# A change to a kernel

A Trainium2 kernel in Tile. Each change is traced through the code before it is run; then its result is given, and at the end why.

## The inputs

From the reference program:

~~~python
D_MODEL = 2048
BATCH = 1
SEQ = 256
DEPTH = 2
EPS = 1e-6
N_EVEN = (DEPTH + 1) // 2
N_ODD = DEPTH // 2
D_CONV = D_MODEL // 2
D_POOL = D_MODEL - D_CONV
CONV_WIDTH = 31
POOL_WINDOWS = (2, 4, 8, 16)
POOL_GROUPS = len(POOL_WINDOWS)
POOL_GROUP_DIM = D_POOL // POOL_GROUPS
D_IN = 2 * D_CONV + D_POOL
FOURIER_GROUPS = 8
FOURIER_GROUP_DIM = D_MODEL // FOURIER_GROUPS
D_FF = 4 * D_MODEL
PLE_DIM = 256
kernel_name = "hybrid_conv_pool_fourier_encoder"
_drawn_inputs = setup_inputs
def setup_inputs(seed: int = 0) -> dict:
    key = jax.random.key(seed)
    ks = iter(jax.random.split(key, 32))
    def w(shape, fan_in):
        return jax.random.normal(next(ks), shape, jnp.float32) * (fan_in ** -0.5)
    def gain(shape):
        return 1.0 + 0.1 * jax.random.normal(next(ks), shape, jnp.float32)
    def small(shape):
        return 0.02 * jax.random.normal(next(ks), shape, jnp.float32)
    return {
        "x": jax.random.normal(next(ks), (BATCH, SEQ, D_MODEL), jnp.float32),
        "p": jax.random.normal(next(ks), (DEPTH, BATCH, SEQ, PLE_DIM), jnp.float32),
        "ev_norm": gain((N_EVEN, D_MODEL)),
        "ev_w_in": w((N_EVEN, D_MODEL, D_IN), D_MODEL),
        "ev_conv_w": w((N_EVEN, CONV_WIDTH, D_CONV), CONV_WIDTH),
        "ev_conv_b": small((N_EVEN, D_CONV)),
        "ev_ln_g": gain((N_EVEN, D_CONV)),
        "ev_ln_b": small((N_EVEN, D_CONV)),
        "ev_pool_w": w((N_EVEN, POOL_GROUPS, POOL_GROUP_DIM, POOL_GROUP_DIM), POOL_GROUP_DIM),
        "ev_pool_scale": gain((N_EVEN, D_POOL)),
        "ev_w_out": w((N_EVEN, D_CONV + D_POOL, D_MODEL), D_CONV + D_POOL),
        "od_norm": gain((N_ODD, D_MODEL)),
        "od_w_out": w((N_ODD, D_MODEL, D_MODEL), D_MODEL),
        "mlp_norm": gain((DEPTH, D_MODEL)),
        "mlp_w1": w((DEPTH, D_MODEL, D_FF), D_MODEL),
        "mlp_w2": w((DEPTH, D_FF, D_MODEL), D_FF),
        "ple_norm": gain((DEPTH, D_MODEL)),
        "ple_w_gate": w((DEPTH, D_MODEL, D_MODEL), D_MODEL),
        "ple_w_proj": w((DEPTH, PLE_DIM, D_MODEL), PLE_DIM),
        "final_norm": gain((D_MODEL,)),
    }
def setup_inputs(seed=0):
    import zlib
    import numpy as np
    out = dict(_drawn_inputs(seed))
    spreads = {}
    factors = {'ev_conv_b': 4.056, 'ev_ln_b': 7.707, 'ple_norm': 3.903}
    for name, (base, spread) in spreads.items():
        noise = np.random.default_rng([zlib.crc32(name.encode()), seed]).standard_normal(out[name].shape)
        drawn = base * np.exp(spread * noise) if base else spread * noise
        out[name] = __import__('jax').numpy.asarray(drawn.astype(out[name].dtype))
    for name, factor in factors.items():
        out[name] = (out[name] * factor).astype(out[name].dtype)
    return out
~~~

## The kernel

This version passes the check below. Parts that the changes do not touch are left out, as marked.

~~~python
import math
from contextlib import ExitStack
import numpy as np
import concourse.bass as bass
import concourse.tile as tile
from concourse import mybir
from concourse.masks import make_identity
from concourse._compat import with_exitstack
F32 = mybir.dt.float32
F32R = mybir.dt.float32r
I32 = mybir.dt.int32
AF = mybir.ActivationFunctionType
ALU = mybir.AluOpType
AX = mybir.AxisListType
P = 128
D = 2048
S = 256
DC = 1024
FF = 8192
TAPS = 31
HALF = 15
EPS = 1e-6
LAYERS = 2
PAD = S + 2 * HALF
SE = S + 2
# ... lines 26 to 31 stand in the diff
PASSES_W_STAYS = ((0, 0), (0, 1), (1, 0))
class Weights:
    def __init__(self, nc, raw_pool, hl_pool, split_ahead, load_ahead):
        self.nc, self.raw_pool, self.hl_pool = nc, raw_pool, hl_pool
        self.split_ahead, self.load_ahead = split_ahead, load_ahead
        self.srcs, self.todo, self.raw, self.ready, self.last = [], [], {}, {}, {}
        self.loaded = self.split = self.used = 0
        self.hold = 10 ** 6
        self.raws = RAW_BUFS - 1
# ... lines 41 to 66 stand in the diff
        w = cols // pieces
        for i in range(pieces):
            self.nc.sync.dma_start(out=t[:, i * w:(i + 1) * w], in_=src[:, i * w:(i + 1) * w])
            if i == 0 and after_first:
                after_first()
        self.raw[self.loaded] = t
# ... lines 73 to 92 stand in the diff
            del self.raw[r]
# ... lines 94 to 100 stand in the diff
        more = True
        while more:
            more = False
            if self.loaded < to_load and len(self.raw) < self.raws:
                self.load()
                more = True
            if self.split < to_split and self.loaded >= self.sources_of(self.split):
                self.divide()
                more = True
    def next(self):
        self.run_ahead()
        self.used += 1
        return self.ready.pop(self.used - 1)
@with_exitstack
def encoder(ctx: ExitStack, tc: tile.TileContext, a, out: bass.AP):
    nc = tc.nc
    const = ctx.enter_context(tc.tile_pool(name="const", bufs=1))
    raw_pool = ctx.enter_context(tc.tile_pool(name="raw_pool", bufs=RAW_BUFS))
    hl_pool = ctx.enter_context(tc.tile_pool(name="hl_pool", bufs=4))
    act_pool = ctx.enter_context(tc.tile_pool(name="act_pool", bufs=10))
    work = ctx.enter_context(tc.tile_pool(name="work", bufs=2))
    small = ctx.enter_context(tc.tile_pool(name="small", bufs=2))
    mm_pool = ctx.enter_context(tc.tile_pool(name="mm_pool", bufs=3, space=bass.MemoryType.PSUM))
    sm_pool = ctx.enter_context(tc.tile_pool(name="sm_pool", bufs=2, space=bass.MemoryType.PSUM))
    ws = Weights(nc, raw_pool, hl_pool, 3, 2)
    def add_in(j):
        for c in range(4):
            ws.add(a["w_in"][j, c], pieces=4 if j == 0 else 1, lo="vector" if j < 1 or j == 1 and c < 2 else "gpsimd")
    def add_out(n, cs, lo):
        for c in cs:
            ws.add(a["ev_w_out"][n, c], lo=lo)
    for j in (0, 1, 2, 4, 3):
        add_in(j)
    ws.add(a["pool_mean"][0], cols=1024, lo="gpsimd")
    add_in(5)
    ws.add(a["pool_w"][0], cols=1024, lo="gpsimd")
    ws.add(a["pool_mean"][1], cols=1024, lo="gpsimd")
    add_out(0, (2,), "gpsimd")
    ws.add(a["pool_w"][1], cols=1024, lo="gpsimd")
    add_out(2, (2, 3), "gpsimd")
    add_out(0, (3,), "gpsimd")
    add_out(1, (2, 3), "gpsimd")
    add_out(3, (2, 3), "vector")
    for n, c in ((0, 0), (1, 0), (0, 1), (1, 1), (2, 0), (2, 1), (3, 0), (3, 1)):
        add_out(n, (c,), "vector")
# ... lines 146 to 175 stand in the diff
    for n in range(4):
        for c in range(4):
            ws.add(a["od_w_out"][n, c])
    add_mlp(1)
    add_ple(1)
    x = const.tile([P, 2, D], F32, name="x")
    vT = const.tile([P, P + 8 * TAPS], F32, name="vT")
    cwT = vT[:, P:].rearrange("p (c k) -> p c k", c=8)
    warm = small.tile([P, 1], F32, name="warm", tag="warm", bufs=1)
    nc.gpsimd.memset(warm, 0.0)
    nc.scalar.activation(warm, warm, AF.Sigmoid)
    nc.sync.dma_start(out=vT, in_=a["vecs"])
    x_in = [act_pool.tile([P, 4, S], F32, tag="act", name=f"x_in{c}") for c in range(4)]
    def load_x(c, k):
        nc.sync.dma_start(out=x_in[c][:, k], in_=a["xT"][c, :, k])
    load_x(0, slice(0, 2))
    ws.load(lambda: load_x(0, slice(2, 4)))
    for c in range(1, 4):
        load_x(c, slice(0, 4))
        if c < 3:
            ws.load()
    ident = const.tile([P, P], F32, name="ident")
# ... lines 198 to 204 stand in the diff
        return tc.manual_schedule(engines={mybir.EngineType.Activation, mybir.EngineType.DVE})
    def put_off(f, steps=4):
        later.append([steps, f])
    def tick():
        for entry in later[:]:
            entry[0] -= 1
            if entry[0] <= 0:
                later.remove(entry)
                entry[1]()
    def act_tile(name):
        return act_pool.tile([P, 2, 4, S], F32R, tag="act", name=name)
    def divide_psum(dst, src, scale):
        hi, lo = dst
        nc.scalar.activation(hi, src, AF.Identity if scale is not None else AF.Copy,
                             scale=1.0 if scale is None else scale)
        if scale is None:
            nc.vector.tensor_tensor(lo, src, hi.bitcast(F32), ALU.subtract)
        else:
            nc.vector.scalar_tensor_tensor(lo, src, scale, hi.bitcast(F32), ALU.mult, ALU.subtract)
    def rsqrt(y, v, scale, shape, pool, tags):
        m = pool.tile(shape, F32, name="rs_m", tag=tags[0])
        nc.vector.tensor_scalar(m, v, scale, EPS, ALU.mult, ALU.add)
        nc.vector.tensor_single_scalar(y.bitcast(I32), m.bitcast(I32), 1, ALU.logical_shift_right)
        nc.vector.tensor_scalar(y.bitcast(I32), y.bitcast(I32), -1.0, RSQRT_MAGIC, ALU.mult, ALU.add)
        for _ in range(3):
            q = pool.tile(shape, F32, name="rs_q", tag=tags[1])
            nc.vector.scalar_tensor_tensor(q, y, -0.5, y, ALU.mult, ALU.mult)
            nc.vector.tensor_tensor(q, q, m, ALU.mult)
            nc.vector.scalar_tensor_tensor(y, q, 1.5, y, ALU.add, ALU.mult)
    class Norm:
        def __init__(self, name, row, parts=4):
            self.name, self.row = name, row
            self.ssq = small.tile([P, 2, parts], F32, name=f"ssq_{name}", tag="ssq")
            if parts > 4:
                nc.vector.memset(self.ssq, 0.0)
            self.rstd = small.tile([P, 2], F32, name=f"rstd_{name}", tag="rstd")
            self.xT = [None] * 4
        def squares(self, c, ts=(0, 1), cols=slice(0, 512), at=None):
            at = c if at is None else at
            for t in ts:
                junk = work.tile([P, 512], mybir.dt.bfloat16, name="junk", tag="junk", bufs=1)
                nc.scalar.activation(junk[:, cols], x[:, t, c * 512 + cols.start:c * 512 + cols.stop], AF.Square,
                                     accum_out=self.ssq[:, t, at:at + 1])
        def finish(self, ts=slice(0, 2)):
            n = ts.stop - ts.start
            tot = small.tile([P, n], F32, name=f"tot_{self.name}", tag="tot")
            nc.vector.tensor_reduce(tot, self.ssq[:, ts], AX.X, ALU.add)
            rsqrt(self.rstd[:, ts], tot, 1.0 / D, [P, n], small, ("rm", "rq"))
        def scale(self, c, src, hs=(0, 1)):
            if hs[0] == 0:
                self.xT[c] = act_tile(f"xT_{self.name}_{c}")
            xt = self.xT[c]
            for h in hs:
                s = src(h)
# ... lines 259 to 265 stand in the diff
                    k = 4 * c + 2 * h + j
# ... lines 267 to 276 stand in the diff
        return [ps[:, :512], ps[:, 512:]]
    def rows_product(ps, acts, kts, first, last, w=None, ts=(0, 1), cols=slice(0, 512)):
# ... lines 279 to 293 stand in the diff
        for w, act in pairs:
            for sw, sa in PASSES_W_STAYS:
                nc.tensor.matmul(out_ps, lhsT=w[sw], rhs=act[sa], start=bank_first and i == 0,
                                 stop=i == n - 1, skip_group_check=True)
                i += 1
    def add_to_x(ps, n, scale=None):
        for t in range(2):
            xs = x[:, t, n * 512:(n + 1) * 512]
            if scale is None:
                nc.vector.tensor_tensor(xs, ps[:, t * 512:(t + 1) * 512], xs, ALU.add)
            else:
                nc.vector.scalar_tensor_tensor(xs, ps[:, t * 512:(t + 1) * 512], scale[:, t:t + 1], xs,
                                               ALU.mult, ALU.add)
    def halves(tile_, *idx):
        return tuple(tile_[(slice(None), h) + idx] for h in range(2))
    norm = Norm("ev", R_EV)
    with in_order():
        for c in range(4):
            def x_part(h):
                return x_in[c][:, 2 * h:2 * h + 2]
            if c == 0:
                norm.scale(c, x_part, (0,))
                ws.divide(lambda: norm.scale(c, x_part, (1,)))
            else:
                norm.scale(c, x_part)
                if c == 3:
                    ws.load()
                ws.divide()
            nc.scalar.activation(x_in[c], x_in[c], AF.Square)
            if c:
                nc.vector.tensor_tensor(x_in[0], x_in[0], x_in[c], ALU.add)
    cv = act_pool.tile([P, 8, S], F32, tag="act", name="cv")
    csum = work.tile([P, 2, S], F32, name="csum", tag="once", bufs=1)
    def first_rstd():
        tot = sm_pool.tile([P, 2], F32, tag="sm", name="tot_ev")
# ... lines 329 to 332 left out
        with tc.high_priority(offset=PRIO):
            rsqrt(norm.rstd, tot, DC / D, [P, 2], small, ("rm", "rq"))
    def conv_in(j):
        ps = psum_mm(f"ps_in{j}")
# ... lines 337 to 345 left out
        with tc.high_priority(offset=PRIO):
# ... lines 347 to 352 left out
    def conv(j, v):
# ... lines 354 to 357 left out
        vp = work.tile([P, 2, PAD], F32, name="vp", tag="vp")
# ... lines 359 to 361 left out
        accs = [sm_pool.tile([P, 512], F32, tag="sm", name=f"acc{j}{e}")[:, :S] for e in range(2)]
        for k in range(TAPS):
            for e, acc in enumerate(accs):
                ch = 2 * j + e
                src = vp[:, e, k:k + S]
# ... lines 367 to 376 left out
        ps = psum_mm(f"ps_pool{j}")
# ... lines 378 to 380 left out
        with tc.high_priority(offset=PRIO):
# ... lines 382 to 386 left out
        ps = psum_mm(f"ps_mean{j}").rearrange("p (e s) -> p e s", e=4)
# ... lines 388 to 392 left out
        with tc.high_priority(offset=PRIO):
# ... lines 394 to 398 left out
        ps = psum_mm(f"ps_pw{j}").rearrange("p (e s) -> p e s", e=4)
# ... lines 400 to 404 left out
        with tc.high_priority(offset=PRIO):
# ... lines 406 to 410 left out
        mean = sm_pool.tile([P, S], F32, tag="sm", name="ln_mean")
# ... lines 412 to 414 left out
        with tc.high_priority(offset=PRIO):
# ... lines 416 to 422 left out
    def layer_norm_swish(sq):
        var = sm_pool.tile([P, S], F32, tag="sm", name="ln_var")
        for e in range(2):
            nc.tensor.matmul(var, lhsT=ones, rhs=sq[:, e], start=e == 0, stop=e == 1)
        with tc.high_priority(offset=PRIO):
            rs = small.tile([P, S], F32, name="ln_rs", tag="ln_rs", bufs=1)
            rsqrt(rs, var, 1.0, [P, S], work, ("sr", "sv"))
            for j in range(2):
                y = act_tile(f"y_conv{j}")
                for e in range(4):
# ... lines 433 to 435 left out
                    sg = work.tile([P, S], F32, name="sg", tag="sr")
                    nc.scalar.activation(sg, cv[:, ch], AF.Sigmoid, scale=g, bias=b)
                    nc.vector.tensor_scalar(cv[:, ch], cv[:, ch], g, b, ALU.mult, ALU.add)
                    nc.vector.tensor_tensor(sg, sg, cv[:, ch], ALU.mult)
                    nc.scalar.activation(y[:, 0, e], sg, AF.Copy)
                    nc.vector.tensor_tensor(y[:, 1, e], sg, y[:, 0, e].bitcast(F32), ALU.subtract)
                ys[j] = y
    def pool_out(n):
        ps = psum_mm(f"ps_outp{n}")
        for c in (2, 3):
            rows_product(ps, ys[c], range(4), c == 2, c == 3)
        add_to_x(ps, n)
# ... lines 448 to 452 left out
    us.append(pool_in(1))
    ys = [None, None, pool_map(0, ms[0])]
    ms.append(pool_mix(1, us[1]))
    pss = [psum_mm("ps_out0")]
    rows_product(pss[0], ys[2], range(4), True, False)
    ys.append(pool_map(1, ms[1]))
    pool_out(2)
    rows_product(pss[0], ys[3], range(4), False, False)
    sq = layer_norm_mean()
    put_off(lambda: layer_norm_swish(sq), 4)
    pss.append(psum_mm("ps_out1"))
    for c in (2, 3):
        rows_product(pss[1], ys[c], range(4), c == 2, False)
    pool_out(3)
    norm = Norm("mlp0", R_MLP)
    for n in range(2):
        rows_product(pss[n], ys[0], range(4), False, False)
    for n in range(4):
        ps = pss[n] if n < 2 else psum_mm(f"ps_out{n}")
        for c in (1,) if n < 2 else (0, 1):
            rows_product(ps, ys[c], range(4), n > 1 and c == 0, c == 1)
        add_to_x(ps, n)
# ... lines 475 to 484 stand in the diff
        def w1(q):
            pss = [psum_mm(f"ps_h{i}_{q}{p}").rearrange("p (e s n) -> p e s n", e=2, s=2) for p in range(2)]
            for c in range(4):
                w = ws.next()
                blocks = [(p, e, kt, slice(kt * 512 + (2 * p + e) * P, kt * 512 + (2 * p + e + 1) * P))
                          for p in range(2) for e in range(2) for kt in range(4)]
                for p, e, kt, ch in blocks:
                    nc.tensor.matmul(pss[p][:, e], lhsT=w[:, 0, ch], rhs=norm.xT[c][:, :, kt],
                                     start=c == 0 and kt == 0, stop=False, skip_group_check=True)
                    if kt == 3 and e == 1:
                        tick()
                for p, e, kt, ch in blocks:
                    nc.tensor.matmul(pss[p][:, e, 1], lhsT=w[:, 1, ch], rhs=norm.xT[c][:, 0, kt],
# ... lines 498 to 552 stand in the diff
                for p in SEVEN[q % 2]:
                    if k % 2 == 0:
                        w = ws.next()
                    for kt in range(2):
                        for m, (s, j) in enumerate(PASSES_W_MOVES):
                            act = {1: h[:, s, kt, :P], 2: h[:, s, 2 + kt, :P], 4: h[:, s, 2 + kt, P:], 5: g[:, s, 0, kt],
                                   6: g[:, s, 1, kt], 7: g[:, s, 2, kt], 3: g[:, s, 3, kt]}[p]
                            col = (k % 2) * 1024 + kt * 512
                            nc.tensor.matmul(psum(p), lhsT=act, rhs=w[:, j, col:col + 512],
                                             start=q % 2 == 0 and kt == 0 and m == 0,
# ... lines 563 to 664 stand in the diff
    nc.gpsimd.memset(top.bitcast(F32), 0.0)
    for c in range(4):
        if c < 3:
            both = psum_mm(f"ps_z{c}").rearrange("p (g t d) -> p g t d", g=2, t=2)
            ps = [both[:, g] for g in range(2)]
        else:
            ps = [sm_pool.tile([P, 2, 256], F32, tag="sm", name=f"ps_z{c}{g}") for g in range(2)]
        for g in range(2):
            for k in range(2):
                for t in range(2):
                    for i, (s, m) in enumerate(PASSES_W_MOVES):
                        nc.tensor.matmul(ps[g][:, t], lhsT=norm.xT[c][:, s, 2 * g + k, t * P:(t + 1) * P],
# ... lines 677 to 679 left out
            tick()
            tick()
        z = act_pool.tile([P, 2, 2, 2, 256], F32R, tag="act", name=f"z{c}")
        for t in range(2):
            if c < 3:
                divide_psum(halves(z, slice(None), t), both[:, :, t], norm.rstd[:, t:t + 1])
            else:
                for g in range(2):
                    divide_psum(halves(z, g, t), ps[g][:, t], norm.rstd[:, t:t + 1])
# ... lines 689 to 691 left out
        zs.append(z)
    def mix(c):
        ps = psum_mm(f"ps_f{c}").rearrange("p (g s) -> p g s", g=2)
        for g in range(2):
            cols_product(ps[:, g, :SE], [
                (halves(zs[c], g, t, slice(odd * P, (odd + 1) * P)),
                 halves(dft, slice(512 + (2 * odd + t) * SE, 512 + (2 * odd + t + 1) * SE)))
                for odd in range(2) for t in range(2)], True)
        f = act_tile(f"f{c}")
        for rev, s in enumerate((slice(0, S), slice(S, 0, -1))):
            divide_psum(halves(f, slice(rev, 4, 2)), ps[:, :, s], None)
        fs.append(f)
    mix(0)
    mix(1)
    ps = sm_pool.tile([P, 512], F32, tag="sm", name="ps_top")[:, :SE]
    cols_product(ps, [(halves(top, t), halves(dft, slice(512 + t * SE, 512 + (t + 1) * SE))) for t in range(2)], True)
    tops = work.tile([8, 2, S], F32R, name="tops", tag="vp")
    divide_psum((tops[:, 0], tops[:, 1]), ps[:8, :S], None)
    ws.hold = len(ws.todo)
    ws.run_ahead()
    mix(2)
    mix(3)
    order.close()
    for g in range(8):
        nc.gpsimd.dma_start(out=fs[g // 2][0:1, :, 2 * (g % 2) + 1].bitcast(F32), in_=tops[g:g + 1].bitcast(F32))
    norm = Norm("mlp1", R_MLP + 16)
    for n in range(4):
        ps = psum_mm(f"ps_od{n}")
        for c in range(4):
            rows_product(ps, fs[c], range(4), c == 0, c == 3)
# ... lines 722 to 728 stand in the diff
    ov = out.rearrange("(t p) d -> p t d", p=P)
    def last(n, t, upto):
        if t is None:
            fin.squares(n)
            cols = slice(n * 512, (n + 1) * 512)
            for t in range(2):
                nc.vector.tensor_tensor(x[:, t, cols], x[:, t, cols], gfin[:, cols], ALU.mult)
            return
        with tc.high_priority(offset=PRIO):
            if t == 0:
                fin.squares(n, (t,))
            else:
                fin.squares(n, (t,), slice(upto - 256, upto), n + upto // 512)
            if upto < 512:
                return
            fin.finish(slice(t, t + 1))
            r = fin.rstd[:, t:t + 1]
            c = [x[:, t, i * 512:(i + 1) * 512] for i in range(4)]
            nc.vector.tensor_scalar(c[0], c[0], r, None, ALU.mult)
            nc.scalar.activation(c[1], c[1], AF.Copy, scale=r)
            nc.sync.dma_start(out=ov[:, t, :1024], in_=x[:, t, :1024])
# ... lines 750 to 756 stand in the diff
    return np.ascontiguousarray(w).reshape(nn // n, kk // k, P, k // P * n)
def _pool_mean():
    m = np.zeros((S, 4, S), np.float64)
    t = np.arange(S)
    for g, win in enumerate((2, 4, 8, 16)):
        lo = np.clip(t - win // 2, 0, S - 1)
        hi = np.clip(t + win // 2 - 1, 0, S - 1) + 1
        for s in range(S):
            m[lo[s]:hi[s], g, s] = 1.0 / (hi[s] - lo[s])
# ... lines 766 to 768 left out
def _dft():
# ... lines 770 to 774 left out
    parts = [m.reshape(2, P, -1).transpose(1, 0, 2).reshape(P, -1) / 16.0 for m in (ch, np.cos(ang * e), np.sin(ang * e))]
    return np.ascontiguousarray(np.concatenate(parts, axis=1)).astype(np.float32)
def _fourier_rows(w):
    order = np.concatenate([np.arange(129), 256 - np.arange(1, 128)])
    return w.reshape(8, 256, D)[:, order].reshape(D, D)
def kernel(**inputs):
# ... lines 781 to 787 left out
    proj = [i["ple_w_proj"][l].reshape(2, P, 4, 512).transpose(2, 1, 0, 3).reshape(4, P, 1024) for l in range(LAYERS)]
# ... lines 789 to 791 left out
    arrays = {
        "x": i["x"][0],
        "xT": i["x"][0].T.reshape(4, 4, P, S).transpose(0, 2, 1, 3),
# ... lines 795 to 803 left out
        "mlp_w1": np.stack([_tiles(i["mlp_w1"][l]) for l in range(LAYERS)]),
        "mlp_w2": np.stack([_tiles(i["mlp_w2"][l]) for l in range(LAYERS)]),
        "ple_w_gate": np.stack([_tiles(i["ple_w_gate"][l]) for l in range(LAYERS)]),
# ... lines 807 to 819 left out
~~~

## The check

Each version is built for the chip and then run in the instruction-level simulator with its race detector on. The run must end, and the outputs must be finite and agree with the reference within bounds. A version can fail by a data race, a semaphore race, a deadlock, NaN or inf, wrong values, a read of memory that it has not written, or a refusal by the build. The simulator fills memory that was never written with NaN and refuses most reads of bytes that still belong to an earlier tile. Tile gives a tile its slot at its first write; tiles of one tag take their slots in the order in which the code first writes them, while other ready work may be reordered; a deadlock over slots is found when the kernel is built.

## Change 1, to the kernel above

~~~diff
--- before.py
+++ after.py
@@ -26,6 +26,7 @@
 PRIO = 400
 RAW_BUFS = 4
 SEVEN = (1, 2, 5, 3, 6, 7, 4), (1, 5, 2, 6, 3, 7, 4)
+LATE_FIRST = 2, 3, 0, 1
 RSQRT_MAGIC = float(0x5F3759DF)
 R_EV, R_MLP, R_PLE, R_OD, R_CB, R_LG, R_LB, R_PS = 0, 16, 48, 80, 96, 104, 112, 120
 PASSES_W_MOVES = ((0, 0), (0, 1), (1, 0))
@@ -41,26 +42,31 @@
     def source(self, src, cols=2048, pieces=1):
         self.srcs.append((src, cols, pieces))
         return len(self.srcs) - 1
-    def made(self, steps, lo="vector"):
+    def made(self, steps):
         for step in steps:
             for r in (step[1][0], step[2][0]) if step[0] == "add" else (step[1][0],):
                 self.last[r] = len(self.todo)
-        self.todo.append((steps, lo))
+        self.todo.append(steps)
     def add(self, src, cols=2048, pieces=1, lo="vector"):
         r, w = self.source(src, cols, pieces), cols // pieces
-        self.made([("split", (r, i * w), i * w, w) for i in range(pieces)], lo)
-    def add_seven(self, tiles):
-        q, parts = 1024, []
+        self.made([("split", (r, i * w), i * w, w, lo) for i in range(pieces)])
+    def add_seven(self, tiles, aside):
+        q, parts, made_of = 1024, [], []
         for k, (x, y) in enumerate(tiles):
             x, y = self.source(x), self.source(y)
             made = {1: ((x, 0), []), 2: ((x, q), []), 3: ((y, q), []), 5: ((x, 0), [((x, 0), (y, 0))]),
                     6: ((x, 0), [((y, 0), (y, q)), ((x, 0), (y, q))]), 7: ((y, 0), []), 4: ((x, 0), [((x, 0), (x, q))])}
-            parts += [(p, *made[p]) for p in SEVEN[k]]
+            parts += [("gpsimd" if p in aside[k] else "vector", *made[p]) for p in SEVEN[k]]
         for k in range(0, len(parts), 2):
             two = list(enumerate(parts[k:k + 2]))
             adds = [("add", to, by, q) for _, (_, _, sums) in two for to, by in sums]
             two.sort(key=lambda part: (len(part[1][2]) > 0, part[0]))
-            self.made(adds + [("split", src, i * q, q) for i, (_, src, _) in two])
+            made_of.append(adds + [("split", src, i * q, q, lo) for i, (lo, src, _) in two])
+        for steps, later in zip(made_of, made_of[1:]):
+            if steps[0][0] == later[0][0] == "add" and later[0][1] != steps[-1][1]:
+                steps.insert(-1, later.pop(0))
+        for steps in made_of:
+            self.made(steps)
     def load(self, after_first=None):
         src, cols, pieces = self.srcs[self.loaded]
         t = self.raw_pool.tile([P, 2048], F32, tag="raw", name=f"raw{self.loaded}")
@@ -73,20 +79,16 @@
         self.loaded += 1
     def divide(self, after_first=None):
         n = self.split
-        steps, lo = self.todo[n]
+        steps = self.todo[n]
         hl = self.hl_pool.tile([P, 2, 2048], F32R, tag="hl", name=f"hl{n}")
-        for i, (what, (r, c), other, w) in enumerate(steps):
+        for i, (what, (r, c), other, w, *lo) in enumerate(steps):
             src = self.raw[r][:, c:c + w]
             if what == "add":
                 self.nc.vector.tensor_tensor(src, src, self.raw[other[0]][:, other[1]:other[1] + w], ALU.add)
                 continue
             to = slice(other, other + w)
             self.nc.scalar.activation(hl[:, 0, to], src, AF.Copy)
-            if lo == "dma":
-                self.nc.scalar.activation(hl[:, 1, to], hl[:, 0, to].bitcast(F32), AF.Copy, scale=-1.0)
-                self.nc.gpsimd.dma_start(out=hl[:, 1, to], in_=self.srcs[r][0][:, c:c + w], accum_op=ALU.add)
-            else:
-                getattr(self.nc, lo).tensor_tensor(hl[:, 1, to], src, hl[:, 0, to].bitcast(F32), ALU.subtract)
+            getattr(self.nc, lo[0]).tensor_tensor(hl[:, 1, to], src, hl[:, 0, to].bitcast(F32), ALU.subtract)
             if i == 0 and after_first:
                 after_first()
         for r in [r for r in self.raw if self.last[r] == n]:
@@ -94,7 +96,7 @@
         self.ready[n] = hl
         self.split += 1
     def sources_of(self, n):
-        return max(r for step in self.todo[n][0] for r in ((step[1][0], step[2][0]) if step[0] == "add" else (step[1][0],))) + 1
+        return max(r for step in self.todo[n] for r in ((step[1][0], step[2][0]) if step[0] == "add" else (step[1][0],))) + 1
     def run_ahead(self):
         to_split = min(len(self.todo), self.used + 1 + self.split_ahead, self.hold)
         to_load = self.sources_of(min(len(self.todo), self.used + 1 + self.split_ahead + self.load_ahead) - 1)
@@ -146,30 +148,40 @@
     def add_mlp(i):
         def w1(q):
             for c in range(4):
-                ws.add(a["mlp_w1"][i, q, c], lo="vector")
-        def w2(f, n):
-            for q in (2 * f, 2 * f + 1):
-                ws.add(a["mlp_w2"][i, n, q])
-        def pair(f):
-            ws.add_seven([(a["mlp_w2"][i, 0, q], a["mlp_w2"][i, 1, q]) for q in (2 * f, 2 * f + 1)])
+                ws.add(a["mlp_w1"][i, q, c], lo="vector" if q == 0 or c == 3 else "gpsimd")
+        def pair(f, n):
+            ws.add_seven([(a["mlp_w2"][i, n, q], a["mlp_w2"][i, n + 1, q]) for q in (2 * f, 2 * f + 1)],
+                         ((1, 2, 3, 7), (1, 2) if f < 7 else (1, 2, 3, 7)))
         w1(0)
         w1(1)
-        for f in range(8):
-            if f < 7:
-                w1(2 * f + 2)
-            w2(f, 2)
-            if f == 7:
-                pair(f)
-            w2(f, 3)
-            if f < 7:
-                pair(f)
-                w1(2 * f + 3)
+        for f in range(7):
+            w1(2 * f + 2)
+            pair(f, 0)
+            w1(2 * f + 3)
+            pair(f, 2)
+        for q in (14, 15):
+            for n in (2, 3):
+                ws.add(a["mlp_w2"][i, n, q], lo="gpsimd")
+        pair(7, 0)
     def add_ple(i):
-        for n in range(4):
-            parts = [(a["ple_w_gate"][i, n, c], 2048) for c in (2, 0, 1, 3)]
-            parts.insert(0 if n == 0 or i == LAYERS - 1 and n == 3 else 4, (a["ple_w_proj"][i, n], 1024))
-            for src, cols in parts:
-                ws.add(src, cols=cols)
+        def gate(n, cs, lo="vector"):
+            for c in cs:
+                ws.add(a["ple_w_gate"][i, n, c], lo=lo)
+        def proj(n, lo="vector"):
+            ws.add(a["ple_w_proj"][i, n], cols=1024, lo=lo)
+        proj(0, "gpsimd")
+        for cs, lo in (((2, 3), "gpsimd"), ((0, 1), "vector")):
+            for n in range(2):
+                gate(n, cs, lo)
+        proj(1)
+        gate(2, LATE_FIRST)
+        proj(2)
+        if i == LAYERS - 1:
+            proj(3)
+            gate(3, LATE_FIRST)
+        else:
+            gate(3, LATE_FIRST)
+            proj(3)
     add_mlp(0)
     add_ple(0)
     ws.add(a["dft"], cols=512 + 4 * SE)
@@ -198,7 +210,6 @@
     make_identity(nc, ident)
     ones = const.tile([P, P], F32, name="ones")
     nc.gpsimd.memset(ones, 1.0 / DC)
-    rows = const.tile([P, S], F32, name="rows")
     sums = const.tile([P, 4 * 512], F32, name="sums")
     later = []
     def in_order():
@@ -259,7 +270,7 @@
                 for j in range(2):
                     k = self.row + 4 * c + 2 * h + j
                     divide_psum((xt[:, 0, 2 * h + j], xt[:, 1, 2 * h + j]), s[:, j], vT[:, k:k + 1])
-        def chunk(self, c, steps=4):
+        def turn(self, c, h):
             def turned(h):
                 tr = sm_pool.tile([P, 2, S], F32, tag="sm", name=f"tr_{self.name}_{c}{h}")
                 for j in range(2):
@@ -267,10 +278,15 @@
                     for t in range(2):
                         nc.tensor.transpose(tr[:, j, t * P:(t + 1) * P], x[:, t, k * P:(k + 1) * P], ident)
                 return tr
+            self.scale(c, turned, (h,))
+        def chunk(self, c, steps=(4, 4), finish=None):
             self.squares(c)
-            put_off(lambda: self.scale(c, turned), steps)
-            if c == 3:
+            for h in range(2):
+                put_off(lambda h=h: self.turn(c, h), steps[h])
+            if c == 3 and finish is None:
                 self.finish()
+            elif finish:
+                put_off(self.finish, finish)
     def psum_mm(name):
         return mm_pool.tile([P, 1024], F32, tag="mm", name=name)
     def halved(ps):
@@ -279,15 +295,15 @@
         w = ws.next() if w is None else w
         if not isinstance(ps, list):
             ps = halved(ps)
-        for kt in kts:
-            for t in ts:
-                for i, (s, m) in enumerate(PASSES_W_MOVES):
-                    nc.tensor.matmul(ps[t][:, cols],
-                                     lhsT=acts[:, s, kt, t * P:(t + 1) * P],
-                                     rhs=w[:, m, kt * 512 + cols.start:kt * 512 + cols.stop],
-                                     start=first and kt == kts[0] and i == 0,
-                                     stop=last and kt == kts[-1] and i == 2)
-            tick()
+        steps = [(t, kt, sm) for sms in (((0, 0), (1, 0)), ((0, 1),)) for t in ts for kt in kts for sm in sms]
+        for i, (t, kt, (s, m)) in enumerate(steps):
+            nc.tensor.matmul(ps[t][:, cols],
+                             lhsT=acts[:, s, kt, t * P:(t + 1) * P],
+                             rhs=w[:, m, kt * 512 + cols.start:kt * 512 + cols.stop],
+                             start=first and kt == kts[0] and s == m == 0,
+                             stop=last and kt == kts[-1] and m == 1)
+            if (i + 1) % (len(steps) // len(kts)) == 0:
+                tick()
     def cols_product(out_ps, pairs, bank_first):
         n = len(pairs) * 3
         i = 0
@@ -475,10 +491,14 @@
         norm.chunk(n)
     def mlp(i, norm, after):
         hidden, forms = {}, {}
+        rows = small.tile([P, S], F32, name=f"rows{i}", tag="ln_rs", bufs=1)
+        more = work.tile([P, 1024], F32, name=f"sums15_{i}", tag="once", bufs=1)
+        most = [work.tile([P, 512], F32, name=f"sums{k}_{i}", tag="vp") for k in (7, 6)]
+        totals = {0: {5: [sums[:, :1024]], 7: [sums[:, 1024:]]}, 2: {5: [more], 7: most}}
         def scales():
             diag = work.tile([P, S], F32, name="diag", tag="sr")
             for t in range(2):
-                nc.vector.tensor_scalar(diag[:, t * P:(t + 1) * P], ident, norm.rstd[:, t:t + 1], None, ALU.mult)
+                nc.scalar.activation(diag[:, t * P:(t + 1) * P], ident, AF.Copy, scale=norm.rstd[:, t:t + 1])
             ps = sm_pool.tile([P, S], F32, tag="sm", name=f"ps_rows{i}")
             nc.tensor.matmul(ps, lhsT=ones, rhs=diag, start=True, stop=True)
             nc.scalar.activation(rows, ps, AF.Copy, scale=float(DC))
@@ -498,55 +518,63 @@
                                      start=False, stop=c == 3 and kt == 3, skip_group_check=True)
                     if kt == 3 and e == 1:
                         tick()
-            h, ss = act_tile(f"h{i}_{q}"), []
-            for p in range(2):
-                e = slice(2 * p, 2 * p + 2)
-                r = work.tile([P, 2, S], F32, name="relu", tag="sr")
-                s = work.tile([P, 2, S], F32, name="relu2", tag="sv")
+            ss = [work.tile([P, 2, S], F32, name="relu2", tag="sv") for p in range(2)]
+            for p, s in enumerate(ss):
+                r = work.tile([P, 2, S], F32, name="half", tag="sr")
                 with tc.high_priority(offset=PRIO):
                     nc.scalar.activation(r, pss[p][:, :, 1], AF.Copy)
                     nc.vector.tensor_tensor(s, pss[p][:, :, 0], r, ALU.add)
-                nc.vector.scalar_tensor_tensor(r, s, 0.0, rows.unsqueeze(1).broadcast_to([P, 2, S]), ALU.max, ALU.mult)
-                nc.scalar.activation(s, r, AF.Square)
-                nc.scalar.activation(h[:, 0, e], s, AF.Copy)
-                nc.vector.tensor_tensor(h[:, 1, e], s, h[:, 0, e].bitcast(F32), ALU.subtract)
-                ss.append(s)
-            g = act_pool.tile([P, 2, 4, 2, P], F32R, tag="act", name=f"g{i}_{q}")
-            a11, a21, a12, a22 = ss[0][:, :, :P], ss[0][:, :, P:], ss[1][:, :, :P], ss[1][:, :, P:]
-            u, v = (work.tile([P, 2, 2, P], F32, name=f"form{k}", tag="sr") for k in range(2))
-            nc.vector.tensor_tensor(v[:, 0], a11, a21, ALU.subtract)
-            nc.vector.tensor_tensor(u[:, 0], a22, a21, ALU.subtract)
-            nc.vector.tensor_tensor(u[:, 1], a11, u[:, 0], ALU.add)
-            nc.vector.tensor_tensor(v[:, 1], a12, u[:, 1], ALU.subtract)
-            for k, src in enumerate((u, v)):
-                to = slice(2 * k, 2 * k + 2)
-                nc.scalar.activation(g[:, 0, to], src, AF.Copy)
-                nc.vector.tensor_tensor(g[:, 1, to], src, g[:, 0, to].bitcast(F32), ALU.subtract)
-            hidden[q], forms[q] = h, g
-        def w2(f, n):
-            ps = psum_mm(f"ps_o{i}_{f}_{n}")
-            for q in (2 * f, 2 * f + 1):
-                rows_product(ps, hidden[q], range(4), q == 2 * f, q == 2 * f + 1)
-            add_to_x(ps, n)
-        def pair(f):
+            def rest():
+                h = act_tile(f"h{i}_{q}")
+                for s in ss:
+                    r = work.tile([P, 2, S], F32, name="relu", tag="sr")
+                    nc.vector.scalar_tensor_tensor(r, s, 0.0, rows.unsqueeze(1).broadcast_to([P, 2, S]), ALU.max, ALU.mult)
+                    nc.scalar.activation(s, r, AF.Square)
+                g = act_pool.tile([P, 2, 4, 2, P], F32R, tag="act", name=f"g{i}_{q}")
+                a11, a21, a12, a22 = ss[0][:, :, :P], ss[0][:, :, P:], ss[1][:, :, :P], ss[1][:, :, P:]
+                u, v = (work.tile([P, 2, 2, P], F32, name=f"form{k}", tag="sr") for k in range(2))
+                parts = [(s[:, :, to], h[:, :, 2 * p:2 * p + 2, to]) for p, (s, to) in enumerate(zip(
+                    ss, (slice(0, P if q < 14 else S), slice(0, S))))]
+                for s, to in parts:
+                    nc.scalar.activation(to[:, 0], s, AF.Copy)
+                nc.vector.tensor_tensor(v[:, 0], a11, a21, ALU.subtract)
+                nc.vector.tensor_tensor(u[:, 0], a22, a21, ALU.subtract)
+                nc.vector.tensor_tensor(u[:, 1], a11, u[:, 0], ALU.add)
+                nc.vector.tensor_tensor(v[:, 1], a12, u[:, 1], ALU.subtract)
+                for k, src in enumerate((u, v)):
+                    nc.scalar.activation(g[:, 0, 2 * k:2 * k + 2], src, AF.Copy)
+                for s, to in parts:
+                    nc.vector.tensor_tensor(to[:, 1], s, to[:, 0].bitcast(F32), ALU.subtract)
+                for k, src in enumerate((u, v)):
+                    to = slice(2 * k, 2 * k + 2)
+                    nc.vector.tensor_tensor(g[:, 1, to], src, g[:, 0, to].bitcast(F32), ALU.subtract)
+                hidden[q], forms[q] = h, g
+            return rest
+        def pair(f, n):
             tiles = {}
+            cols = n * 512
             def psum(p):
                 key, half = {1: ("a", 0), 5: ("a", 1), 2: ("b", 0), 3: ("b", 1), 7: ("c", 0), 6: ("c", 1), 4: ("d", 0)}[p]
                 if key not in tiles:
-                    name = f"ps_s{i}_{f}{key}"
+                    name = f"ps_s{i}_{f}{n}{key}"
                     tiles[key] = sm_pool.tile([P, 512], F32, tag="sm", name=name) if key == "d" else psum_mm(name)
                 return tiles[key][:, half * 512:(half + 1) * 512]
             def gather(p):
                 if p == 3:
-                    nc.vector.tensor_tensor(x[:, 0, :1024], tiles["b"], x[:, 0, :1024], ALU.add)
+                    to = x[:, 0, cols:cols + 1024]
+                    nc.vector.tensor_tensor(to, tiles["b"], to, ALU.add)
                 elif p == 4:
-                    nc.vector.tensor_tensor(x[:, 1, :512], tiles["d"], x[:, 1, :512], ALU.add)
+                    to = x[:, 1, cols:cols + 512]
+                    nc.vector.tensor_tensor(to, tiles["d"], to, ALU.add)
                 elif p in (5, 7):
-                    ps, to = (tiles["a"], sums[:, :1024]) if p == 5 else (tiles["c"], sums[:, 1024:])
-                    if f == 0:
-                        nc.scalar.activation(to, ps, AF.Copy)
-                    else:
-                        nc.vector.tensor_tensor(to, ps, to, ALU.add)
+                    at = 0
+                    for to in totals[n][p]:
+                        ps = tiles["a" if p == 5 else "c"][:, at:at + to.shape[-1]]
+                        at += to.shape[-1]
+                        if f == 0:
+                            nc.scalar.activation(to, ps, AF.Copy)
+                        else:
+                            nc.vector.tensor_tensor(to, ps, to, ALU.add)
             k = 0
             for q in (2 * f, 2 * f + 1):
                 h, g = hidden[q], forms[q]
@@ -563,102 +591,120 @@
                                              stop=q % 2 == 1 and kt == 1 and m == 2)
                     tick()
                     k += 1
-                    if q % 2 and p in (6, 7, 4):
-                        for done in {6: (5,), 7: (3,), 4: (7, 4)}[p]:
+                    if q % 2 and p in (3, 4):
+                        for done in {3: (5, 3), 4: (7, 4)}[p]:
                             gather(done)
-        def pair_end():
-            m1, m5, m7, m6 = (sums[:, k * 512:(k + 1) * 512] for k in range(4))
-            c11, c12, c21, c22 = (x[:, t, n * 512:(n + 1) * 512] for t in range(2) for n in range(2))
+        def pair_end(n, between=None):
+            m1, m5 = (totals[n][5][0][:, k * 512:(k + 1) * 512] for k in range(2))
+            m7, m6 = totals[n][7] if n else (sums[:, k * 512:(k + 1) * 512] for k in (2, 3))
+            c11, c12, c21, c22 = (x[:, t, k * 512:(k + 1) * 512] for t in range(2) for k in (n, n + 1))
             add, sub = ((lambda to, p, q, op=op: nc.vector.tensor_tensor(to, p, q, op)) for op in (ALU.add, ALU.subtract))
             add(c11, c11, m1)
             sub(m6, m6, m1)
             sub(c21, c21, m6)
             add(c21, c21, m7)
-            after.chunk(0, 10)
+            if between:
+                between()
             sub(m5, m6, m5)
             add(c12, c12, m5)
             add(c22, c22, m5)
             sub(c22, c22, m7)
-            after.chunk(1, 13)
         put_off(scales, 10)
         ws.raws = RAW_BUFS
-        w1(0)
-        w1(1)
-        for f in range(8):
-            if f < 7:
-                w1(2 * f + 2)
-            w2(f, 2)
-            if f < 7:
-                w2(f, 3)
-                pair(f)
-                w1(2 * f + 3)
-                continue
+        w1(0)()
+        w1(1)()
+        with in_order():
+            for f in range(7):
+                rest = w1(2 * f + 2)
+                pair(f, 0)
+                put_off(rest, 1)
+                rest = w1(2 * f + 3)
+                pair(f, 2)
+                put_off(rest, 1)
+            put_off(lambda: pair_end(2), 2)
             pT = embedding(i)
-            after.chunk(2)
-            pair(f)
-            with tc.high_priority(offset=PRIO):
-                pair_end()
-            w2(f, 3)
-            after.chunk(3, 8)
-        return pT
+            pss = {n: psum_mm(f"ps_o{i}_{n}") for n in (2, 3)}
+            for q in (14, 15):
+                for n in (2, 3):
+                    rows_product(pss[n], hidden[q], range(4), q == 14, q == 15)
+                    if q == 15:
+                        add_to_x(pss[n], n)
+                        after.chunk(n, {2: (7, 14), 3: (16, 16)}[n], 0)
+            pair(7, 0)
+            put_off(lambda: pair_end(0, lambda: after.chunk(0, (6, 7), 0)), 2)
+            put_off(lambda: after.chunk(1, (9, 10), 13), 2)
+            pe = psum_mm(f"ps_e{i}_0")
+            rows_product(pe, pT, range(2), True, True)
+        return pT, pe
     def embedding(i):
         pt = work.tile([P, 2, S], F32, name="pt", tag="sv")
         nc.sync.dma_start(out=pt, in_=a["pT"][i])
         pT = act_pool.tile([P, 2, 2, S], F32R, tag="act", name=f"pT{i}")
-        divide_psum(halves(pT), pt, None)
+        nc.scalar.activation(pT[:, 0], pt, AF.Copy)
+        nc.gpsimd.tensor_tensor(pT[:, 1], pt, pT[:, 0].bitcast(F32), ALU.subtract)
         return pT
-    def embed(i, pT, norm, after, gate_chunk=None, order=None):
-        for n in range(4):
-            final = gate_chunk is not None and n == 3
-            if final:
+    def embed(i, pT, pe, norm, after, gate_chunk=None, order=None):
+        def gated(n, pe, pg, t, cols=slice(0, 512)):
+            xs = x[:, t, n * 512 + cols.start:n * 512 + cols.stop]
+            with tc.high_priority(offset=PRIO):
+                g = work.tile([P, 512], F32, name="gate", tag="sr")[:, cols]
+                nc.scalar.activation(g, pg[t][:, cols], AF.Sigmoid, scale=norm.rstd[:, t:t + 1])
+                nc.vector.tensor_tensor(g, pe[t][:, cols], g, ALU.mult)
+                nc.vector.tensor_tensor(xs, xs, g, ALU.add)
+        def done(n, pe, pg):
+            for t in range(2):
+                gated(n, halved(pe), halved(pg), t)
+            if gate_chunk is not None:
+                gate_chunk(n, None, None)
+            else:
+                after.chunk(n)
+        pes, pgs = [pe], []
+        for c in LATE_FIRST:
+            if c in (2, 0):
+                late = c == 0
+                for n in range(2):
+                    if not late:
+                        pgs.append(psum_mm(f"ps_g{i}_{n}"))
+                    for k in (c, c + 1):
+                        rows_product(pgs[n], norm.xT[k], range(4), k == 2, k == 1)
+                    if late and n == 0:
+                        done(0, pes[0], pgs[0])
+        pes.append(psum_mm(f"ps_e{i}_1"))
+        rows_product(pes[1], pT, range(2), True, True)
+        done(1, pes[1], pgs[1])
+        for n in range(2, 4):
+            if gate_chunk is not None and n == 3:
                 pg = [psum_mm(f"ps_g{i}_{n}{k}") for k in range(3)]
                 pe = [sm_pool.tile([P, 512], F32, tag="sm", name=f"ps_e{i}_{n}{t}") for t in range(2)]
                 rows_product(pe, pT, range(2), True, True)
-            else:
-                pg = psum_mm(f"ps_g{i}_{n}")
-                pe = psum_mm(f"ps_e{i}_{n}")
-                if n == 0:
-                    rows_product(pe, pT, range(2), True, True)
-            if n == 3:
-                ws.hold = ws.used + 7
-            pe, pg = (halved(k) if not isinstance(k, list) else k for k in (pe, pg))
-            def gated(t, cols=slice(0, 512), pg=pg):
-                xs = x[:, t, n * 512 + cols.start:n * 512 + cols.stop]
-                with tc.high_priority(offset=PRIO):
-                    g = work.tile([P, 512], F32, name="gate", tag="sr")[:, cols]
-                    nc.scalar.activation(g, pg[t][:, cols], AF.Sigmoid, scale=norm.rstd[:, t:t + 1])
-                    nc.vector.tensor_tensor(g, pe[t][:, cols], g, ALU.mult)
-                    nc.vector.tensor_tensor(xs, xs, g, ALU.add)
-            if final:
+                pg = [halved(k) for k in pg]
                 w = [ws.next() for _ in range(4)]
-                for k, c in enumerate((2, 0, 1, 3)):
-                    rows_product(pg[:1], norm.xT[c], range(4), k == 0, k == 3, w[k], (0,))
-                gated(0)
+                for k, c in enumerate(LATE_FIRST):
+                    rows_product([pg[0][0], None], norm.xT[c], range(4), k == 0, k == 3, w[k], (0,))
+                gated(n, pe, pg[0], 0)
                 gate_chunk(n, 0, 512)
                 for h in range(2):
                     cols = slice(h * 256, (h + 1) * 256)
-                    for k, c in enumerate((2, 0, 1, 3)):
-                        rows_product([None, pg[1 + h]], norm.xT[c], range(4), k == 0, k == 3, w[k], (1,), cols)
-                    gated(1, cols, [None, pg[1 + h]])
+                    for k, c in enumerate(LATE_FIRST):
+                        rows_product(pg[1 + h], norm.xT[c], range(4), k == 0, k == 3, w[k], (1,), cols)
+                    gated(n, pe, pg[1 + h], 1, cols)
                     gate_chunk(n, 1, cols.stop)
-            else:
-                for k, c in enumerate((2, 0, 1, 3)):
-                    rows_product(pg, norm.xT[c], range(4), k == 0, k == 3)
-                if n:
-                    rows_product(pe, pT, range(2), True, True)
-                if order is not None and n == 3:
-                    order.enter_context(in_order())
-                for t in range(2):
-                    gated(t)
-                if gate_chunk is not None:
-                    gate_chunk(n, None, None)
-                else:
-                    after.chunk(n)
+                continue
+            pg = psum_mm(f"ps_g{i}_{n}")
+            pe = psum_mm(f"ps_e{i}_{n}")
+            if n == 3:
+                ws.hold = ws.used + 7
+            for k, c in enumerate(LATE_FIRST):
+                rows_product(pg, norm.xT[c], range(4), k == 0, k == 3)
+            rows_product(pe, pT, range(2), True, True)
+            if order is not None and n == 3:
+                order.enter_context(in_order())
+            done(n, pe, pg)
     nple = Norm("ple0", R_PLE)
-    pT = mlp(0, norm, nple)
+    pT, pe = mlp(0, norm, nple)
     norm = Norm("od", R_OD)
     order = ctx.enter_context(ExitStack())
-    embed(0, pT, nple, norm, order=order)
+    embed(0, pT, pe, nple, norm, order=order)
     dft = ws.next()
     zs, fs = [], []
     top = work.tile([P, 2, 2, P], F32R, name="top", tag="once", bufs=1)
@@ -722,7 +768,7 @@
         add_to_x(ps, n)
         norm.chunk(n)
     nple = Norm("ple1", R_PLE + 16)
-    pT = mlp(1, norm, nple)
+    pT, pe = mlp(1, norm, nple)
     gfin = act_pool.tile([P, D], F32, tag="act", name="gfin")
     nc.scalar.dma_start(out=gfin, in_=a["final_norm"].partition_broadcast(P))
     fin = Norm("fin", None, 5)
@@ -750,7 +796,7 @@
             nc.vector.scalar_tensor_tensor(c[3], c[3], r, gfin[:, 1536:], ALU.mult, ALU.mult)
             nc.scalar.activation(c[2], c[2], AF.Copy, scale=r)
             nc.sync.dma_start(out=ov[:, t, 1024:], in_=x[:, t, 1024:])
-    embed(1, pT, nple, None, last)
+    embed(1, pT, pe, nple, None, last)
 def _tiles(w, k=512, n=512):
     kk, nn = w.shape
     w = w.reshape(kk // k, k // P, P, nn // n, n).transpose(3, 0, 2, 1, 4)
~~~

### Trace

1. Hunks in order.
- `LATE_FIRST` is added.
- `Weights`: `lo` moves into each step; `add_seven` takes `aside` and moves one "add" into the previous entry; the "dma" branch goes. Tags "raw", "hl"; GpSimd now writes `hl[:, 1]` for MLP and PLE weights too.
- `add_mlp`, `add_ple`: new queue order, Strassen pairs for n=0 and n=2.
- `rows` leaves `const`.
- `Norm.turn`, `chunk(steps, finish)`: tag "sm".
- `rows_product`: new matmul order, start flags, ticks.
- `mlp`: `rows` on "ln_rs", `more` on "once", `most` on "vp"; `diag` on ScalarE; `rest()` deferred ("sv", "sr", "act"); `pair(f, n)`, `pair_end(n)`; `in_order()`.
- `embedding` uses GpSimd; `embed` reordered ("mm").

2. Does the queue order match `ws.next()`? MLP queue: w1(0), w1(1), per f w1, pair(f,0), w1, pair(f,2), then (14,2), (14,3), (15,2), (15,3), pair(7,0). `mlp` consumes the same, 14 parts giving 7 entries per pair. PLE queue: proj0; gate0(2,3), gate1(2,3), gate0(0,1), gate1(0,1); proj1; gate2; proj2; then gate3/proj3, swapped for the last layer. `embed` acts at c=2 and c=0 only, `for n`, `for k in (c, c + 1)`, in that order.

3. Does the moved add clobber a split? Entries hold parts (1,2), (5,3), (6,7), (4,1'), (5',2'), (6',3'), (7',4').
- E1 = add x0+=y0, split yq, split x0. E2 = add y0+=yq, add x0+=yq, splits. `later[0][1]`=(y,0) differs from (x,0), so y0+=yq goes before E1's last split, after x0+=y0 has read y0. Values hold.
- E2 now starts with add x0+=yq; E3 starts with x0+=xq on (x,0); E2's last step after the sort is split x0, equal, so nothing moves.
- E3 ends with split (x,0); E4 starts with x'0+=y'0, target (x',0), different, so it moves. After insertion E3 is: add x0+=xq, split x'0 (part 1', no sums, sorted first), add x'0+=y'0, split x0. Part 1' is split before the add.
- E4 now begins with "split": no move. E5 to E6: E6's add targets (x',0), and E5's last step is split x'0: no move.
`last` and `sources_of` are computed after the moves. E3 needs x, x', y'; y left at E2, so three raws fit in `RAW_BUFS` 4. E0 does not start with an add.

4. `rows_product` flags. For each t the first matmul into `ps[t]` is kt=kts[0], (0,0), with start; the (1,0) and (0,1) passes follow without. `ps[0]`, `ps[1]` are 512 fp32 each, one bank apiece; the Trainium skill, PSUM, says a first matmul clears bits only over its own bank, so t=1's start leaves t=0 open. Ticks: 24/4 gives four per call, 12/2 two for `pT`. In the final branch `pg[1 + h][1]` is a separate tile per h.

5. Is `h[:, :, 0:2, P:]` read unwritten? For q<14 `parts` writes only `slice(0, P)` of e=0,1. `pair` reads `h[:, s, kt, :P]`, `h[:, s, 2 + kt, :P]`, `h[:, s, 2 + kt, P:]`, all written. `rows_product(..., hidden[q])` reads the whole tile only for q=14, 15, which take `slice(0, S)`.

6. Deferred `rest`. f=0: rest(2) is put off after pair(0,0), fires at the first tick in w1(3), and is needed at pair(1,0). rest(15) and `pair_end(2)` are put off after pair(6,2); they fire at ticks 1 and 2 of rows_product(14,2). hidden[14] came in w1(15); hidden[15] is needed two calls later. `pair_end(2)` precedes `add_to_x(pss[2], 2)` and `after.chunk(2)`.

7. Slots of "sv" (2). `ss` of w1(q) is first written at the end of w1(q); the previous `ss` is released by its rest, called directly for w1(0) and w1(1) and otherwise fired at that w1's first tick. For w1(2f+2) with f of 1 or more: rest(2f+1) fires inside it. At the end `pt` is first written by a DMA traced before rest(15), while ss(15) holds both slots. The DMA waits on the sync queue for rest(15), whose ScalarE and VectorE work needs no later load. `pT[:, 0]`'s ScalarE copy, however, is traced inside `in_order()` before rest(15), which fires at the first tick of the following `rows_product`.

8. Following that order. `in_order()` returns `tc.manual_schedule(engines={Activation, DVE})`, used here to keep those two engines in written order. ScalarE's written order is: w1(15) half copies, pair(6,2) splits, `nc.scalar.activation(pT[:, 0], pt, AF.Copy)`, then rest(15)'s `nc.scalar.activation(s, r, AF.Square)`.
- The `pT` copy reads `pt`, so it waits for the DMA.
- The DMA writes `pt`, tag "sv", pool `work` with `bufs=2`; both slots belong to ss(15), written by `tensor_tensor(s, pss[p][:, :, 0], r, ALU.add)` before.
- ss(15) is released only after rest(15)'s Square and Copy on ScalarE, which stand behind the `pT` copy.
Could a tick fire rest(15) earlier? `put_off(rest, 1)` follows pair(6,2), and `put_off(lambda: pair_end(2), 2)` and `pT = embedding(i)` come next with no tick and no `ws.next()` between. The cycle closes. In the passing code `ss` was consumed inside w1 itself, so `pt` found a slot; the deferral removes that. The body of `manual_schedule` is not printed; the finding rests on its use as an in-order section for those engines.

9. "mm" (3 slots). In pair(f,0) w1's two tiles were read by the half copies already traced, so a, b, c take slots; SEVEN[0] needs c at its fifth part. At the tail `pss[2]`, `pss[3]` free after `add_to_x`. In `embed`, pe0, pg0, pg1 fill three; `done(0, ...)` frees two before pe1. No cycle there.

10. New names. `rows` is written in `scales` at tick 10 of w1(0)'s 16, before `rest`. `more` and `most` are first written at f=0 by `AF.Copy`; `most` is ordered (7, 6) and `gather(7)` copies c's halves 7 then 6, matching `m7, m6`. `more` is 4 KiB per partition, at least twice `csum`, a growth of at most 2 KiB; the total cannot be formed. GpSimd operands `src`, `hl`, `pt`, `pT` are all SBUF.

11. Deferred turns. After chunk(2) come 4 ticks plus pair's 14: 7 and 14 fire; chunk(3)'s 16, 16 fire at pe's second tick, before `embed` reads xT[2], xT[3]. `pair_end(0)` fires there too; turns 0 and 1 fire within the 16 ticks of c=2, and `finish` at 13 precedes `done(0)`. `finish=0` skips both branches.

12. Weighing. Values, flags and first writes hold. The one fault is the "sv" cycle of step 8: ScalarE's in-order `pT` copy waits on `pt`, which waits on ss(15), which waits on ScalarE. A slot deadlock is found at build, ahead of any run. A refusal for space remains possible but unshown. The forecast is a deadlock.

Verdict before the run: it deadlocks (chance of passing: 17 in 100).

### Result

The version deadlocked.

~~~text
DeadlockException: Deadlock detected!
Tile top_8078 (needed by I-8079, InstMemset from kernel.py::711) is waiting for a slot of tag 'once' of pool 'work' (bufs=1); all of that tag's slots are held by sums15_0_2096.
Tile pt_6993 (needed by I-6994, InstDMACopy from kernel.py::641) is waiting for a slot of tag 'sv' of pool 'work' (bufs=2); all of that tag's slots are held by relu2_6848, relu2_6849.
If the tiles on a line above must be live at the same time, raise bufs= for their tag or give some of them another tag.
  line 862, in kernel: with tile.TileContext(nc) as tc, tc.manual_schedule(engines={mybir.EngineType.PE, mybir.EngineType.SP}):
~~~

## Trying a fix

Step 8 found it: `pt_6993` needs an "sv" slot, and `relu2_6848` and `relu2_6849` are ss(15). The `top_8078` line follows from it: `sums15_0_2096` is `more`, last used by the stalled `pair_end(2)`. `embedding` must be traced after rest(15).

~~~diff
--- before.py
+++ after.py
@@ -623,5 +623,4 @@
                 put_off(rest, 1)
             put_off(lambda: pair_end(2), 2)
-            pT = embedding(i)
             pss = {n: psum_mm(f"ps_o{i}_{n}") for n in (2, 3)}
             for q in (14, 15):
@@ -631,4 +630,5 @@
                         add_to_x(pss[n], n)
                         after.chunk(n, {2: (7, 14), 3: (16, 16)}[n], 0)
+            pT = embedding(i)
             pair(7, 0)
             put_off(lambda: pair_end(0, lambda: after.chunk(0, (6, 7), 0)), 2)
~~~

The first tick of the (14, 2) product traces rest(15), and the second `pair_end(2)`, so both "sv" slots and the "once" slot have their last uses before `pt` is written. `pT` is still traced before `rows_product(pe, pT, ...)`. Tag "act" then holds four hidden and form tiles plus `pT` and later turns, under 10. Left over are SBUF space, about 1 KiB more per partition than before, and values that the deadlock hid; neither looks likely to fail. Chance of passing: 82 in 100.

The patched version passed the check.

The pass confirms step 8's cycle and that the "once" wait followed from it; the patched version was not run on a chip. The patch removes the cycle and keeps the rest of the change: it only places `embedding` after the (15, 3) product. Against "must be traced after rest(15)": a separate tag for `pt` would also break the cycle. The forecast's "about 1 KiB" rests partly on left-out lines. The passing run shows that the space fits.

## Why change 1 failed

The rule comes from the message and the code: a tile cannot take its slot until a holder's readers have run, so when no slot of the tag is free, an in-order engine must not have the new tile's consumer ahead of a reader of every holder on that same engine. In the passing kernel the readers of `ss` stood inside `w1` itself, so each `w1` had traced them before anything else asked for an "sv" slot.

On a chip. The build stops while the instructions are being ordered, so no program exists and nothing reaches a chip.

The trace in hindsight. The forecast was right, and step 8 decided it. That step rested on the unprinted body of `manual_schedule`, and the result agrees with its reading. Step 7 holds in "whose ScalarE and VectorE work needs no later load". The one `divide()` traced between the `pt` DMA and rest(15), in rows_product(14,2)'s `ws.next()`, splits entry (15,3), whose raw the last but one `ws.next()` of pair(6,2) had already loaded. The trace did not foresee the `top` wait on "once". The space doubt of steps 10 and 12 is settled, since the patched version keeps `more` and `most`.

To carry over. When a tile's readers are deferred through `put_off` inside an in-order section, list every new tile of the same tag traced before the deferred code fires. If the deferred readers hold the last slots of its tag, and an in-order engine has the new tile's consumer ahead of a reader of every holder on the same engine, the build deadlocks.
